# A change to a kernel

A Trainium2 kernel in Tile. Each change is traced through the code before it is run; then its result is given, and at the end why.

## The inputs

From the reference program:

~~~python
D_MODEL = 1024
BATCH = 1
SEQ = 1024
DEPTH = 1
GRID_W = 64
CTX_LEN = 256
ATT_HEADS = 16
ATT_KV_HEADS = 4
ATT_HEAD_DIM = 64
ATT_GROUP = ATT_HEADS // ATT_KV_HEADS
WINDOW = 128
ATT_BLOCK = 128
ROPE_BASE = 10000.0
ATT_SCALE = ATT_HEAD_DIM ** -0.5
ML_HEADS = 4
ML_QK_DIM = 128
ML_V_DIM = 256
ML_CHUNK = 128
D_FF = 2816
CONV_W = 3
EPS = 1e-6
NEG_INF = -1e30
ATT_Q_W = ATT_HEADS * ATT_HEAD_DIM
ATT_KV_W = ATT_KV_HEADS * ATT_HEAD_DIM
ML_QK_W = ML_HEADS * ML_QK_DIM
ML_V_W = ML_HEADS * ML_V_DIM
ML_GATE_W = 2 * 2 * ML_HEADS
IN_SPLITS = (ATT_Q_W, ATT_KV_W, ATT_KV_W, ML_QK_W, ML_QK_W, ML_V_W, ML_V_W, ML_GATE_W, D_MODEL, D_MODEL)
IN_W = ATT_Q_W + 2 * ATT_KV_W + 2 * ML_QK_W + 2 * ML_V_W + ML_GATE_W + 2 * D_MODEL
kernel_name = "hybrid_mlstm_swa_dit_layer"
_drawn_inputs = setup_inputs
def setup_inputs(seed: int = 0) -> dict:
    key = jax.random.key(seed)
    ks = jax.random.split(key, 24)
    f32 = jnp.float32
    def nrm(k, shape, scale):
        return jax.random.normal(k, shape, f32) * scale
    gate_offset = jnp.array([0.0, 3.0], f32).reshape(1, 1, 2, 1)
    return {
        "x": nrm(ks[0], (BATCH, SEQ, D_MODEL), 1.0),
        "c": nrm(ks[1], (BATCH, D_MODEL), 1.0),
        "ctx": nrm(ks[2], (BATCH, CTX_LEN, D_MODEL), 1.0),
        "c_ctx": nrm(ks[3], (D_MODEL,), 1.0),
        "w_mod": nrm(ks[4], (DEPTH, D_MODEL, 6 * D_MODEL), 0.5 * D_MODEL ** -0.5),
        "b_mod": nrm(ks[5], (DEPTH, 6 * D_MODEL), 0.02),
        "norm1_w": 1.0 + nrm(ks[6], (DEPTH, D_MODEL), 0.02),
        "w_in": nrm(ks[7], (DEPTH, D_MODEL, IN_W), D_MODEL ** -0.5),
        "q_norm_w": 1.0 + nrm(ks[8], (DEPTH, ATT_HEAD_DIM), 0.02),
        "k_norm_w": 1.0 + nrm(ks[9], (DEPTH, ATT_HEAD_DIM), 0.02),
        "attn_sink": nrm(ks[10], (DEPTH, ATT_HEADS), 0.5),
        "ml_gate_b": gate_offset + nrm(ks[11], (DEPTH, 2, 2, ML_HEADS), 0.3),
        "ml_norm_w": 1.0 + nrm(ks[12], (DEPTH, ML_V_W), 0.02),
        "w_branch_att": nrm(ks[13], (DEPTH, ATT_Q_W, D_MODEL), ATT_Q_W ** -0.5),
        "w_branch_ml": nrm(ks[14], (DEPTH, ML_V_W, D_MODEL), ML_V_W ** -0.5),
        "w_out": nrm(ks[15], (DEPTH, D_MODEL, D_MODEL), D_MODEL ** -0.5),
        "norm2_w": 1.0 + nrm(ks[16], (DEPTH, D_MODEL), 0.02),
        "w_up": nrm(ks[17], (DEPTH, D_MODEL, 2 * D_FF), D_MODEL ** -0.5),
        "conv_w": nrm(ks[18], (DEPTH, CONV_W, 2 * D_FF), CONV_W ** -0.5),
        "conv_b": nrm(ks[19], (DEPTH, 2 * D_FF), 0.02),
        "w_down": nrm(ks[20], (DEPTH, D_FF, D_MODEL), D_FF ** -0.5),
    }
def setup_inputs(seed=0):
    import zlib
    import numpy as np
    out = dict(_drawn_inputs(seed))
    spreads = {}
    factors = {'ctx': 4.151,
     'b_mod': 2.872,
     'norm1_w': 8.0,
     'q_norm_w': 8.0,
     'k_norm_w': 8.0,
     'attn_sink': 8.0,
     'ml_norm_w': 33.067,
     'norm2_w': 8.0,
     'conv_b': 8.0}
    for name, (base, spread) in spreads.items():
        noise = np.random.default_rng([zlib.crc32(name.encode()), seed]).standard_normal(out[name].shape)
        drawn = base * np.exp(spread * noise) if base else spread * noise
        out[name] = jnp.asarray(drawn.astype(out[name].dtype))
    for name, factor in factors.items():
        out[name] = (out[name] * factor).astype(out[name].dtype)
    return out
~~~

## The kernel

This version passes the check below. Parts that the changes do not touch are left out, as marked.

~~~python
import math
from contextlib import ExitStack
import concourse.bass as bass
import concourse.tile as tile
from concourse import mybir
from concourse._compat import with_exitstack
F32 = mybir.dt.float32
F32R = mybir.dt.float32r
AF = mybir.ActivationFunctionType
ALU = mybir.AluOpType
AX = mybir.AxisListType
PSUM = bass.MemoryType.PSUM
DRAM = bass.MemoryType.DRAM
P = 128
D = 1024
L = 1024
NCTX = 256
NT = NCTX + L
KT = D // P
NB = L // P
NCB = NCTX // P
NBLK = NT // P
HD = 64
NKV = 4
GRP = 4
MLH = 4
DQK = 128
DV = 256
DVA = 258
# ... lines 30 to 35 left out
def copy_act(nc, out, in_, scale=1.0):
    nc.scalar.activation(out, in_, AF.Copy, scale=scale)
def split_from(nc, hi, lo, src, eng="v"):
    copy_act(nc, hi, src)
    (nc.vector if eng == "v" else nc.gpsimd).tensor_tensor(lo, src, hi.bitcast(F32), op=ALU.subtract)
class Weights:
    def __init__(self, nc, tc, ctx, width, bufs, raw_bufs, name):
        self.nc = nc
        self.W = width
        self.name = name
        self.n = 0
        self.rp = ctx.enter_context(tc.tile_pool(name=f"{name}_raw", bufs=raw_bufs, reuse_waits="tile"))
        self.hp = ctx.enter_context(tc.tile_pool(name=f"{name}_h", bufs=bufs, reuse_waits="tile"))
        self.lp = ctx.enter_context(tc.tile_pool(name=f"{name}_l", bufs=bufs, reuse_waits="tile"))
    def pair(self, src, n, mul=None):
# ... lines 51 to 53 left out
        raw = self.rp.tile([P, 2, self.W], F32, tag="raw", name=f"{self.name}r{i}")[:, :, :n]
# ... lines 55 to 58 left out
        lo = self.lp.tile([P, 2, self.W], F32R, tag="l", name=f"{self.name}l{i}")[:, :, :n]
        split_from(nc, h, lo, raw)
        return h, lo
    def load(self, src, n):
        out = []
        for k2 in range(KT // 2):
            h, lo = self.pair(src[:, 2 * k2 : 2 * k2 + 2, :], n)
            for j in range(2):
                out.append((h[:, j], lo[:, j]))
        return out
def mm3(nc, ps, lhs, rhs, ls, rs, start=True, stop=True):
    n = len(lhs)
    for i in range(n):
        lh, ll = lhs[i]
        rh, rl = rhs[i]
        nc.tensor.matmul(ps, lh[:, ls], rh[:, rs], start=start and i == 0, stop=False)
        nc.tensor.matmul(ps, lh[:, ls], rl[:, rs], start=False, stop=False)
        nc.tensor.matmul(ps, ll[:, ls], rh[:, rs], start=False, stop=stop and i == n - 1)
def sl(a, n):
    return slice(a, a + n)
@with_exitstack
def layer_kernel(ctx: ExitStack, tc: tile.TileContext, A: dict, out: bass.AP, dbg=None):
    nc = tc.nc
    dbg = dbg or {}
    cp = ctx.enter_context(tc.tile_pool(name="cp", bufs=1, reuse_waits="tile"))
    dr = ctx.enter_context(tc.tile_pool(name="dr", bufs=1, space=DRAM, reuse_waits="tile"))
    ident = cp.tile([P, P], F32, name="ident")
# ... lines 86 to 88 left out
    attT_d = dr.tile([2, D, L], F32, name="attT_d")
    mlT_d = dr.tile([D, L], F32, name="mlT_d")
    sga_d = dr.tile([D, L], F32, name="sga_d")
    sgm_d = dr.tile([D, L], F32, name="sgm_d")
    vecT = cp.tile([P, 256], F32, name="vecT")
# ... lines 94 to 96 left out
    hp = ph1.enter_context(tc.tile_pool(name="hTp", bufs=1, reuse_waits="tile"))
    hH = [hp.tile([P, L], F32R, name=f"hH{k}") for k in range(KT)]
    hL = [hp.tile([P, L], F32R, name=f"hL{k}") for k in range(KT)]
    hT = list(zip(hH, hL))
    gtile = hp.tile([P, NBLK, 16], F32, name="gtile")
    gb = hp.tile([P, 16], F32, name="gb")
    rq = hp.tile([P, NB, 16], F32, name="rq")
# ... lines 104 to 123 stand in the diff
    mk_d = dr.tile([2, MLH * DQK, L], F32, name="mk_d")
    mkf_d = dr.tile([MLH * DQK, L], F32, name="mkf_d")
# ... lines 126 to 132 stand in the diff
        open_banks()
# ... lines 134 to 145 stand in the diff
        stage_tail(E, st)
    psx.close()
# ... lines 148 to 153 stand in the diff
        wp = st.enter_context(tc.tile_pool(name="stw", bufs=2, reuse_waits="tile"))
        xp = st.enter_context(tc.tile_pool(name="stx", bufs=5, reuse_waits="tile"))
        rows = sp.tile([P, 2, P], F32, name="vrows")
        nc.sync.dma_start(rows, A["vecs"].rearrange("(a p) c -> p a c", p=P))
        pv = tp_tile("pv")
# ... lines 159 to 161 left out
        sil = sp.tile([P, KT, 2], F32, name="sil")
# ... lines 163 to 177 left out
        pm0 = s_tile("pm0")
        pm = [pm0[:2, 0:512], pm0[:2, 512:1024], mm_tile("pm2")[:2], mm_tile("pm3")[:2]]
        xc = []
# ... lines 181 to 187 stand in the diff
                    sil[:, k],
                    w[:, (n % 2) * 512 : (n % 2 + 1) * 512],
                    start=k == 0,
# ... lines 191 to 198 left out
        for k2 in range(KT // 2):
            pt = tp_tile(f"xct{k2}")
            for j in range(2):
                for c in range(NCB):
                    k = 2 * k2 + j
                    nc.tensor.transpose(
# ... lines 205 to 211 stand in the diff
                copy_act(nc, dst, pm[n])
            else:
                nc.vector.tensor_copy(dst, pm[n])
# ... lines 215 to 266 left out
        for c in range(NCB):
# ... lines 268 to 281 left out
            for i, src in enumerate((kk, kl)):
                pt = tp_tile(f"kct{c}_{i}")
# ... lines 284 to 286 left out
                copy_act(nc, kct, pt)
                nc.sync.dma_start(E.kc_d[:, :, i, c * P : (c + 1) * P], kct.bitcast(F32).rearrange("p (h t) -> p h t", h=NKV))
        wvc = wts.load(A["w_vc"], 256)
# ... lines 290 to 299 stand in the diff
            if i % 2 == 0:
                latents(i // 2, xs if i == 0 else [load_norm(NCB + 4 + c) for c in range(4)])
            w = wts.load(A["w_cx"][i], 388)
# ... lines 303 to 325 stand in the diff
    with ExitStack() as st:
        tp = st.enter_context(tc.tile_pool(name="chT", bufs=1, reuse_waits="tile"))
        T = [[tp.tile([P, 1024], F32R, name=f"T{n}{x}{k}") for x in "hl"] for k in range(H) for n in ("13", "42")]
        T13, T42 = T[0::2], T[1::2]
        rawp = st.enter_context(tc.tile_pool(name="chr", bufs=2, reuse_waits="tile"))
        op4p = st.enter_context(tc.tile_pool(name="cho", bufs=8, reuse_waits="tile"))
        op2p = st.enter_context(tc.tile_pool(name="chq", bufs=3, reuse_waits="tile"))
# ... lines 333 to 339 stand in the diff
            return op2p.tile([P, 512], dt, tag="o2", name="c" + name)
        def bank(tag, n):
            return ps.tile([P, 512], F32, tag=tag, name="c" + n)
# ... lines 343 to 349 left out
        U = Units(
# ... lines 351 to 353 left out
        def sums(k):
            top, bot = op4(f"ft{k}", F32), op4(f"fb{k}", F32)
            nc.sync.dma_start(top, E.h_d[k * P : (k + 1) * P])
            nc.sync.dma_start(bot, E.h_d[(k + H) * P : (k + H + 1) * P])
            tt = nc.vector.tensor_tensor
            tt(top[:, t0], top[:, t1], top[:, t0], op=ALU.subtract)
            tt(top[:, t1], bot[:, t1], top[:, t1], op=ALU.subtract)
            tt(bot[:, t1], bot[:, t1], top[:, t0], op=ALU.subtract)
# ... lines 362 to 370 stand in the diff
            return rp.tile([P, 512], F32R, tag="pr", name=name, bufs=4)
        def store_split(src, dst, nm):
            hi, lo = pr(f"{nm}h"), pr(f"{nm}l")
# ... lines 374 to 411 left out
        def done(j, kind, i, us):
# ... lines 413 to 418 left out
            for c, u in enumerate(us):
                c += 2 * i
                r = sl(c * P, P)
                if kind in ("mk", "mq"):
# ... lines 423 to 425 left out
                    d = E.mk_d if kind == "mk" else E.mq_d
                    for t in range(2):
                        ts = sl(t * 512, 512)
# ... lines 429 to 490 stand in the diff
        for r in range(2):
            nc.sync.dma_start(K[r * HD : (r + 1) * HD, :, :L].bitcast(F32), E.k_d[g].rearrange("x i d t -> (i d) x t"))
        nc.sync.dma_start(K[:, :, L:].bitcast(F32), E.kc_d[:, g])
        V = kp.tile([P, NK, P], F32R, tag="V", name=f"V{g}")
# ... lines 495 to 498 left out
        nc.sync.dma_start(q.bitcast(F32), E.q_d[g].rearrange("h x i d t -> (x i d) h t")[:, :, t * 512 : (t + 1) * 512])
    def scores(g, b):
        n = f"{g}_{b}"
# ... lines 502 to 524 stand in the diff
            )
            Ps.append(pm)
        nc.gpsimd.tensor_tensor(st4[:, 8:12], st4[:, 0:4], sink[:, 4 * g : 4 * g + 4], op=ALU.add)
        nc.scalar.activation(st4[:, 8:12], st4[:, 8:12], AF.Exp)
        nc.gpsimd.tensor_tensor(st4[:, 8:12], st4[:, 8:12], st4[:, 4:8], op=ALU.add)
        nc.vector.reciprocal(st4[:, 12:16], st4[:, 8:12])
        for h in range(4):
            nc.gpsimd.tensor_scalar(Ps[h][:, :W], Ps[h][:, :W], st4[:, 12 + h : 13 + h], 1.0, op0=ALU.mult, op1=ALU.mult)
        S3[(g, b)] = (Ps, b0, b1)
# ... lines 534 to 546 stand in the diff
            v = G[g][1][:, vb]
            nc.tensor.matmul(po, v, ph, start=kb == 0, stop=False)
            nc.tensor.matmul(po, v, plo, start=False, stop=kb == nk - 1)
        o2 = wp.tile([P, 512], F32, tag="o2", name=f"o2{n}", bufs=2)
        copy_act(nc, o2, po)
        for i in range(2):
            nc.sync.dma_start(
# ... lines 554 to 584 stand in the diff
            if b == 0:
                load_q(g, 1)
# ... lines 587 to 599 stand in the diff
    mp = st.enter_context(tc.tile_pool(name="ml1", bufs=1, reuse_waits="tile"))
    ml = Ctx()
    zz = mp.tile([P, P], F32, name="zz")
# ... lines 603 to 606 left out
    def gate_math():
        with ExitStack() as sg:
            gp = sg.enter_context(tc.tile_pool(name="gt", bufs=1, reuse_waits="tile"))
# ... lines 610 to 706 left out
    ml.mp, ml.GC, ml.gate_math = mp, GC, gate_math
    return ml
def stage_mlstm(E, st, ml):
    nc, tc, A, ident, expo, hT, dr = E.nc, E.tc, E.A, E.ident, E.expo, E.hT, E.dr
    mm_tile, tp_tile, s_tile, mlT_d, gtile = E.mm_tile, E.tp_tile, E.s_tile, E.mlT_d, E.gtile
# ... lines 712 to 718 stand in the diff
    nc.sync.dma_start(mlmask, A["mlmask"])
    ones2 = mp.tile([P, 4], F32, name="ones2")
    nc.gpsimd.memset(ones2, 0.0)
    nc.gpsimd.memset(ones2[:, 0:1], 1.0)
    def b512(name):
        return wp.tile([P, 512], F32R, tag="b512", name=name, bufs=15)
    H = {}
    def orders(h):
# ... lines 727 to 739 stand in the diff
        nc.sync.dma_start(raw, E.mkf_d[rows])
        kc = kp.tile([P, NCB, DQK], F32, tag="kc", name=f"kc{h}")
        nc.sync.dma_start(kc, E.kx_d[:, :, rows].rearrange("c p d -> p c d"))
        ks, kT = [kc[:, c] for c in range(NCB)], []
        for t in range(2):
            hl = b512(f"kh{h}_{t}"), b512(f"kl{h}_{t}")
# ... lines 746 to 748 left out
            pt = E.tp_tile(f"kT{h}_{t}")
# ... lines 750 to 752 left out
            kb = kp.tile([P, 4, DQK], F32, tag="kb", name=f"kb{h}_{t}", bufs=4)
            copy_act(nc, kb.rearrange("p c d -> p (c d)"), pt)
            ks += [kb[:, c] for c in range(4)]
        H[h].update(k=ks, kT=kT)
    def load_q(h):
        qT = []
        for t in range(2):
            hl = b512(f"qh{h}_{t}"), b512(f"ql{h}_{t}")
            for x in range(2):
                nc.sync.dma_start(hl[x].bitcast(F32), E.mq_d[x, h * DQK : (h + 1) * DQK, t * 512 : (t + 1) * 512])
            qT.append(hl)
        H[h]["qT"] = qT
# ... lines 765 to 780 stand in the diff
        else:
            j = (NCB - 1 - c) if c < NCB else NCB + (NBLK - 1 - c)
        return d * 64 + h * NBLK + j
    def core(h):
# ... lines 785 to 815 left out
        def step(d, i, c, first):
# ... lines 817 to 838 left out
            if i < NBLK - 1:
# ... lines 840 to 853 left out
                if i >= NCB - 1:
                    ch = wp.tile([P, DVA], F32R, tag=f"CH{d}", name=f"CH{nm}", bufs=2)
                    cl = wp.tile([P, DVA], F32R, tag=f"CL{d}", name=f"CL{nm}", bufs=2)
                    split_from(nc, ch, cl, Cs[d])
# ... lines 858 to 863 stand in the diff
                seen.add(c)
        hd["hf"] = hf
    def readout(h):
        hf = H[h]["hf"]
        halves = (1, 0) if h % 2 == 0 else (0, 1)
        for t in halves:
            for c in range(4):
# ... lines 871 to 874 left out
                nc.scalar.activation(junk, x, AF.Square, accum_out=rr[:, 0:1])
                nc.gpsimd.tensor_scalar(rr[:, 0:1], rr[:, 0:1], 1.0 / DV, EPS, op0=ALU.mult, op1=ALU.add)
                nc.gpsimd.tensor_tensor(rr[:, 1:2], rr[:, 0:1], expo[:, 0:1], op=ALU.pow)
# ... lines 878 to 884 stand in the diff
                    nc.tensor.transpose(pt[:, c * P : (c + 1) * P], hf[:, 4 * t + c, v * P : (v + 1) * P], ident)
                nc.vector.scalar_tensor_tensor(
                    o, pt, mlw[:, 2 * h + v : 2 * h + v + 1], o, op0=ALU.mult, op1=ALU.mult
                )
                nc.sync.dma_start(mlT_d[r0 : r0 + P, t * 512 : (t + 1) * 512], o)
    wp = st.enter_context(tc.tile_pool(name="mlw", bufs=2, reuse_waits="tile"))
# ... lines 891 to 901 left out
def stage_tail(E, st):
    nc, tc, A, ident, expo, vecT, dr, out, dbg = E.nc, E.tc, E.A, E.ident, E.expo, E.vecT, E.dr, E.out, E.dbg
    attT_d, mlT_d, sga_d, sgm_d = E.attT_d, E.mlT_d, E.sga_d, E.sgm_d
    mm_tile, tp_tile, s_tile = E.mm_tile, E.tp_tile, E.s_tile
    V_N2, V_BM, V_CB, V_CW = 24, 32, 80, 124
    tp1 = st.enter_context(tc.tile_pool(name="tl1", bufs=1, reuse_waits="tile"))
    sX, sA = ExitStack(), ExitStack()
    rawp = st.enter_context(tc.tile_pool(name="ffr", bufs=2, reuse_waits="tile"))
    op4p = st.enter_context(tc.tile_pool(name="ffo", bufs=10, reuse_waits="tile"))
    op2p = st.enter_context(tc.tile_pool(name="ffq", bufs=4, reuse_waits="tile"))
    xts = [sX.enter_context(tc.tile_pool(name=f"xt{i}", bufs=8, reuse_waits="tile")) for i in range(7)]
# ... lines 913 to 917 left out
    def load_w(src, nm, gate=None):
        out = []
        for k4 in range(2):
            raw = rawp.tile([P, 4, 512], F32, tag="raw", name=f"{nm}r{k4}")
# ... lines 922 to 933 left out
    mp = sM.enter_context(tc.tile_pool(name="tlm", bufs=1, reuse_waits="tile"))
# ... lines 935 to 941 left out
    def load_T(src, nm, pools):
        r = [[], []]
        for t in range(2):
            for k in range(KT):
                raw = op2(f"{nm}r{k}_{t}", F32)
# ... lines 947 to 951 left out
                hl = [x512(f"{nm}{x}{k}_{t}", pool=pools[t][k // 4]) for x in "hl"]
                split_from(nc, hl[0], hl[1], raw)
                r[t].append(hl)
        return r
# ... lines 956 to 971 stand in the diff
                nc.tensor.matmul(ps, ones, rows[:, n * 512 : (n + 1) * 512], start=True, stop=True)
                nc.vector.tensor_tensor(dst[:, n * 512 : (n + 1) * 512], ps, bb[:, n * 512 : (n + 1) * 512], op=ALU.add)
        else:
            ps = mm_tile(f"ms{q}")
            for k in range(KT):
                nc.tensor.matmul(ps[:, k : k + 1], rows[:, k * P : (k + 1) * P], ones[:, 0:1], start=True, stop=True)
            b0 = V_BM + (2 + q) * KT
            nc.vector.tensor_tensor(m2[:, q - 1], ps[:, :KT], vecT[:, b0 : b0 + KT], op=ALU.add)
    aT = load_T([attT_d[0], attT_d[1]], "aT", ((0, 1), (2, 6)))
    for n in range(2):
# ... lines 982 to 988 stand in the diff
                sg = mp.tile([P, 512], F32, tag="sg", name=f"sga{n}_{c}_{t}", bufs=3)
                r0 = n * 512 + c * P
# ... lines 991 to 998 stand in the diff
    yT = [[None] * KT, [None] * KT]
    for n in range(2):
# ... lines 1001 to 1016 left out
    accp = sA.enter_context(tc.tile_pool(name="accp", bufs=8, side="right", reuse_waits="tile"))
    acc = [None] * NB
    for b in (4, 5, 6, 7, 0, 1, 2, 3):
        acc[b] = accp.tile([P, D], F32, tag="a", name=f"acc{b}")
# ... lines 1021 to 1023 left out
        ps = mm_tile(f"op{n}_{b}")
        mm3(nc, ps, yT[b // 4], w, sl((b % 4) * P, P), sl(0, 512))
        half = acc[b][:, n * 512 : (n + 1) * 512]
        nc.vector.tensor_tensor(half, ps, half, op=ALU.add)
# ... lines 1028 to 1036 left out
    def scale(b, dst=None):
        nc.vector.tensor_scalar(acc[b] if dst is None else dst, acc[b], RS[b][:, 3:4], None, op0=ALU.mult)
    H = KT // 2
    B = {}
    homes = dict(b11=5, b21=6, t2=4, t1=0, b22=1, t3=2, t4=3)
    def put(m, k, src, s=slice(0, 512)):
# ... lines 1043 to 1046 left out
        nc.scalar.activation(f, pt, AF.Identity, bias=m2[:, 0, k : k + 1], scale=m2[:, 1, k : k + 1])
# ... lines 1048 to 1060 left out
        pt = tp_tile(f"x2p{g}_{k}")
# ... lines 1062 to 1080 left out
    psc = E.psx_s
    U = Units(
# ... lines 1083 to 1085 left out
    )
    w = load_w(A["w_o"][0], "wo0", g1b[:, 0:512])
    for b in (4, 5, 6, 7, 0, 1, 2, 3):
        project(0, b, w)
    w = load_w(A["w_o"][1], "wo1", g1b[:, 512:1024])
    E.psx_s.close()
    psc = st.enter_context(tc.tile_pool(name="ps_c", bufs=2, space=PSUM, reuse_waits="tile"))
    E.c_tile = lambda n: psc.tile([P, 512], F32, tag="C", name=n)
    for b in range(4):
        project(1, b, w)
        square(b)
    xs = [(x512(f"xna{b}", F32, 4), x512(f"xnb{b}", F32, 4)) for b in range(4)]
    for b in range(4):
# ... lines 1099 to 1141 left out
    E.__dict__.update(xm_d=xm_d, g2b=g2b, sA=sA, sX=sX, x512=x512, rawp=rawp, op4=op4, op2=op2, accp=accp, U=U)
    stage_ffn(E, st)
def product(nc, ps, lhs, rhs, start, stop=True):
# ... lines 1145 to 1147 left out
        nc.tensor.matmul(ps, lh, rh, start=start and i == 0, stop=False, skip_group_check=True)
        nc.tensor.matmul(ps, lh, rl, start=False, stop=False, skip_group_check=True)
        nc.tensor.matmul(ps, ll, rh, start=False, stop=stop and i == n - 1, skip_group_check=True)
class Units:
    def __init__(self, nc, src, raw, op4, op2, bank, out, B):
        self.nc, self.src, self.raw, self.op4, self.op2, self.bank, self.out, self.B = nc, src, raw, op4, op2, bank, out, B
        self.raws, self.R1, self.mid, self.S, self.Q = {}, {}, {}, {}, {}
# ... lines 1155 to 1165 left out
        self.raws[j] = raw = self.raw(f"ur{j}")
# ... lines 1167 to 1181 left out
    def first(self, j):
        self.first_mm(j)
        self.first_ev(j)
    def prep(self, j):
        raw, t = self.raws[j], self.nc.vector.tensor_tensor
# ... lines 1187 to 1190 left out
        self.S[j] = s12
        self.Q[j] = [self.pair(j, "q1", self.op4, s12)]
    def prep2(self, j):
        raw, t = self.raws.pop(j), self.nc.vector.tensor_tensor
# ... lines 1195 to 1220 left out
def stage_ffn(E, st):
    nc, tc, A, vecT, dr, out = E.nc, E.tc, E.A, E.vecT, E.dr, E.out
    xm_d, g2b, U, ur = E.xm_d, E.g2b, E.U, E.accp
# ... lines 1224 to 1250 left out
        raw = rawp.tile([P, 2, D], F32, tag="raw", name=f"dr{t}_{i}")
# ... lines 1252 to 1272 left out
    sA.close()
    NI = NFC // 2
    dx = st.enter_context(tc.tile_pool(name="ffx", bufs=4, side="right", reuse_waits="tile"))
    TAIL = 3
    for t in range(2):
        xm = [dx.tile([P, D], F32, tag="xm", name=f"xm{t}_{c}") for c in range(4)]
        banks = [E.c_tile, E.c_tile, E.tp_tile, E.tp_tile, E.tp_tile, E.mm_tile, E.mm_tile, E.mm_tile]
        ps = [[banks[2 * c + n](f"dn{t}_{c}_{n}") for n in range(2)] for c in range(4)]
        ops = []
        for i in range(NI):
            if t + i > 0:
                fr = dx.tile([P, 2, 512], F32, tag="fr", name=f"fr{t}_{i}", bufs=3)
                ready = operands(t, i, f_tile(fr, t, i), w_tile(t, i), E.x512)
# ... lines 1286 to 1305 left out
def host_arrays(inp):
# ... lines 1307 to 1309 left out
    def pk(w):
        return np.ascontiguousarray(w.reshape(-1, P, w.shape[1]).transpose(1, 0, 2))
# ... lines 1312 to 1320 left out
    wm = f["w_mod"][0]
# ... lines 1322 to 1326 left out
    aq, ak, av = wi[:, 0:1024], wi[:, 1024:1280], wi[:, 1280:1536]
    mq, mk, mv, mo = wi[:, 1536:2048], wi[:, 2048:2560], wi[:, 2560:3584], wi[:, 3584:4608]
    mg, ga, gm = wi[:, 4608:4624], wi[:, 4624:5648], wi[:, 5648:6672]
    a["w_kc"], a["w_vc"] = pk(ak), pk(av)
    cat = lambda *w: pk(np.concatenate(w, axis=1))
    a["w_v"] = cat(av, mg)
    cx = np.concatenate([mk, mv, mg], axis=1)
    a["w_cx"] = np.stack([pk(cx[:, i * 388 : (i + 1) * 388]) for i in range(4)])
# ... lines 1335 to 1341 stand in the diff
    a["w_ba"], a["w_bm"], a["w_o"] = halves(f["w_branch_att"][0]), halves(f["w_branch_ml"][0]), halves(f["w_out"][0])
    wu = f["w_up"][0]
    a["w_up"] = np.stack(
# ... lines 1345 to 1348 left out
    a["qkw"] = np.stack([np.tile(w[0].reshape(2, 32)[i], 4) for w in (f["q_norm_w"], f["k_norm_w"]) for i in range(2)], axis=1)
# ... lines 1350 to 1355 left out
    a["ropeT"] = np.stack([np.tile(r.T, (4, 1)) for r in (np.cos(ang), np.sin(ang))]).astype(np.float32)
    a["blk"] = np.kron(np.eye(4), np.ones((32, 32))).astype(np.float32)
    i = np.arange(P)
# ... lines 1359 to 1366 stand in the diff
    return {k: np.ascontiguousarray(v) for k, v in a.items()}
def kernel(**inputs):
    import numpy as np
# ... lines 1370 to 1373 left out
    A = {
# ... lines 1375 to 1382 left out
~~~

## The check

Each version is built for the chip and then run in the instruction-level simulator with its race detector on. The run must end, and the outputs must be finite and agree with the reference within bounds. A version can fail by a data race, a semaphore race, a deadlock, NaN or inf, wrong values, a read of memory that it has not written, or a refusal by the build. The simulator fills memory that was never written with NaN and refuses most reads of bytes that still belong to an earlier tile. Tile gives a tile its slot at its first write; tiles of one tag take their slots in the order in which the code first writes them, while other ready work may be reordered; a deadlock over slots is found when the kernel is built.

## Change 1, to the kernel above

~~~diff
--- before.py
+++ after.py
@@ -104,20 +104,18 @@
     psx = ExitStack()
     psx_s = ExitStack()
     def open_banks():
-        ps1 = psx.enter_context(tc.tile_pool(name="ps_mm", bufs=3, space=PSUM, reuse_waits="tile"))
+        ps1 = psx.enter_context(tc.tile_pool(name="ps_mm", bufs=2, space=PSUM, reuse_waits="tile"))
         pst = psx.enter_context(tc.tile_pool(name="ps_tp", bufs=3, space=PSUM, reuse_waits="tile"))
         pss = psx_s.enter_context(tc.tile_pool(name="ps_s", bufs=1, space=PSUM, reuse_waits="tile"))
         E.mm_tile = lambda name: ps1.tile([P, 512], F32, tag="mm", name=name)
         E.tp_tile = lambda name: pst.tile([P, 512], F32, tag="tp", name=name)
-        E.s_tile = lambda name: pss.tile([P, 1024], F32, tag="s", name=name)
+        E.s_tile = lambda name: pss.tile([P, 1536], F32, tag="s", name=name)
     kx_d = dr.tile([NCB, P, MLH * DQK], F32, name="kx_d")
-    vx_d = dr.tile([NCB, P, MLH * DV], F32, name="vx_d")
-    m2_d = dr.tile([4, P, D], F32, name="m2_d")
     q_d = dr.tile([NKV, GRP, 2, 2, 32, L], F32, name="q_d")
     k_d = dr.tile([NKV, 2, 2, 32, L], F32, name="k_d")
     kc_d = dr.tile([P, NKV, 2, NCTX], F32, name="kc_d")
     v_d = dr.tile([P, NKV, NCB + NB, P], F32, name="v_d")
-    mv_d = dr.tile([P, NB, MLH * DV], F32, name="mv_d")
+    mv_d = dr.tile([P, 2, NCB + NB, MLH * DV], F32, name="mv_d")
     h_d = dr.tile([D, L], F32, name="h_d")
     mo_d = dr.tile([D, L], F32, name="mo_d")
     mq_d = dr.tile([2, MLH * DQK, L], F32, name="mq_d")
@@ -126,7 +124,7 @@
     E = Ctx()
     E.__dict__.update(
         nc=nc, tc=tc, A=A, ident=ident, expo=expo, vecT=vecT, mods=mods, hT=hT, gtile=gtile, gb=gb, dr=dr, out=out,
-        attT_d=attT_d, psx_s=psx_s, mlT_d=mlT_d, sga_d=sga_d, sgm_d=sgm_d, kx_d=kx_d, vx_d=vx_d, m2_d=m2_d, dbg=dbg,
+        attT_d=attT_d, psx_s=psx_s, mlT_d=mlT_d, sga_d=sga_d, sgm_d=sgm_d, kx_d=kx_d, dbg=dbg,
         h_d=h_d, mo_d=mo_d, mq_d=mq_d, mk_d=mk_d, mkf_d=mkf_d, q_d=q_d, k_d=k_d, kc_d=kc_d, v_d=v_d, mv_d=mv_d, rq=rq,
     )
     with ExitStack() as st:
@@ -134,12 +132,13 @@
         stage_startup(E)
         psx_s.close()
         psx.close()
-    stage_channel(E)
+    sF = stage_channel(E)
     open_banks()
     with ExitStack() as st:
         ml = mlstm_setup(E, st)
         with ExitStack() as sa:
             stage_attention(E, sa, ml)
+        sF.close()
         stage_mlstm(E, st, ml)
     ph1.close()
     with ExitStack() as st:
@@ -148,6 +147,10 @@
 def stage_startup(E):
     nc, tc, A, ident, expo, vecT, mods = E.nc, E.tc, E.A, E.ident, E.expo, E.vecT, E.mods
     mm_tile, tp_tile, s_tile = E.mm_tile, E.tp_tile, E.s_tile
+    E.sVw = ExitStack()
+    vp = E.sVw.enter_context(tc.tile_pool(name="wvp", bufs=1, side="right", reuse_waits="tile"))
+    vw = [vp.tile([P, KT, 272], F32R, name=f"wv{x}") for x in "hl"]
+    E.w_v = [(vw[0][:, k], vw[1][:, k]) for k in range(KT)]
     with ExitStack() as st:
         wts = Weights(nc, tc, st, 400, 5, 2, "w1")
         sp = st.enter_context(tc.tile_pool(name="st1", bufs=1, reuse_waits="tile"))
@@ -181,7 +184,7 @@
         for k in range(KT):
             for n in range(4):
                 if n % 2 == 0:
-                    w = wp.tile([P, 1024], F32, tag="wm", name=f"wm{k}_{n}", bufs=6)
+                    w = wp.tile([P, 1024], F32, tag="wm", name=f"wm{k}_{n}", bufs=5)
                     nc.sync.dma_start(w, A["w_modA"][:, k, n * 512 : n * 512 + 1024])
                 nc.tensor.matmul(
                     pm[n],
@@ -205,7 +208,7 @@
                         pt[:, (2 * j + c) * P : (2 * j + c + 1) * P], xc[c][:, k * P : (k + 1) * P], ident
                     )
             nc.vector.tensor_copy(xcT[:, 2 * k2 : 2 * k2 + 2], pt.rearrange("p (k t) -> p k t", k=2))
-        mrow = [wp.tile([P, 1024], F32, tag="wm", name=f"mrow{i}", bufs=6)[:2] for i in range(2)]
+        mrow = [wp.tile([P, 1024], F32, tag="wm", name=f"mrow{i}", bufs=5)[:2] for i in range(2)]
         for n in range(4):
             dst = mrow[n // 2][:, (n % 2) * 512 : (n % 2 + 1) * 512]
             if n % 2:
@@ -290,10 +293,11 @@
         pvc = both("pvc", wvc, 256)
         def values(ps, b):
             v4 = ps[:, :256].rearrange("p (h d) -> p h d", d=HD)
-            vt = wp.tile([P, NKV, P], F32R, tag="vt", name=f"vt{b}", bufs=2)
+            vt = vp.tile([P, NKV, P], F32R, tag="vt", name=f"vt{b}", bufs=2)
             copy_act(nc, vt[:, :, 0:HD], v4)
             nc.vector.tensor_tensor(vt[:, :, HD:P], v4, vt[:, :, 0:HD].bitcast(F32), op=ALU.subtract)
             nc.sync.dma_start(E.v_d[:, :, b], vt.bitcast(F32))
+        E.values = values
         for c in range(NCB):
             values(pvc[c], c)
         for i in range(4):
@@ -303,23 +307,24 @@
             pcx = both(f"cx{i}_", w, 388)
             for c in range(NCB):
                 ps = pcx[c]
-                kvx = wp.tile([P, 388], F32, tag="kvx", name=f"kvx{i}_{c}", bufs=3)
+                kvx = wp.tile([P, 388], F32, tag="kvx", name=f"kvx{i}_{c}", bufs=2)
                 a, z = i * 388, (i + 1) * 388
                 mk, mv = min(max(512 - a, 0), 388), min(1536 - a, 388)
                 if mk > 0:
                     copy_act(nc, kvx[:, :mk], ps[:, :mk], scale=DQK ** -0.5)
                     nc.sync.dma_start(E.kx_d[c][:, a : a + mk], kvx[:, :mk])
                 if mk < mv:
-                    nc.vector.tensor_copy(kvx[:, mk:mv], ps[:, mk:mv])
-                    nc.sync.dma_start(E.vx_d[c][:, a + mk - 512 : a + mv - 512], kvx[:, mk:mv])
+                    n = mv - mk
+                    hl = [wp.tile([P, 388], F32R, tag=f"vx{x}", name=f"vx{x}{i}_{c}", bufs=1)[:, :n] for x in "hl"]
+                    split_from(nc, *hl, ps[:, mk:mv])
+                    for x in range(2):
+                        nc.sync.dma_start(E.mv_d[:, x, c, a + mk - 512 : a + mv - 512], hl[x].bitcast(F32))
                 if mv < 388:
                     nc.vector.tensor_tensor(E.gtile[:, c], ps[:, mv:388], E.gb, op=ALU.add)
-        w = wts.load(A["w_v"], 272)
-        for b in range(NB):
-            ps = mm_tile(f"pv{b}")
-            mm3(nc, ps[:, :272], E.hT, w, sl(b * P, P), sl(0, 272))
-            nc.vector.tensor_tensor(E.gtile[:, NCB + b], ps[:, 256:272], E.gb, op=ALU.add)
-            values(ps, NCB + b)
+        for k2 in range(KT // 2):
+            raw = wts.rp.tile([P, 2, 400], F32, tag="raw", name=f"wvr{k2}")[:, :, :272]
+            nc.sync.dma_start(raw, A["w_v"][:, 2 * k2 : 2 * k2 + 2])
+            split_from(nc, *[x[:, 2 * k2 : 2 * k2 + 2] for x in vw], raw)
 def stage_channel(E):
     nc, tc, A, hT, vecT, expo, ident = E.nc, E.tc, E.A, E.hT, E.vecT, E.expo, E.ident
     H = KT // 2
@@ -333,7 +338,6 @@
         up = st.enter_context(tc.tile_pool(name="chu", bufs=3, reuse_waits="tile"))
         ps = st.enter_context(tc.tile_pool(name="ps_c", bufs=2, space=PSUM, reuse_waits="tile"))
         s1 = ExitStack()
-        rp = s1.enter_context(tc.tile_pool(name="chp", bufs=1, reuse_waits="tile"))
         def op4(name, dt=F32R):
             return op4p.tile([P, 1024], dt, tag="o4", name="c" + name)
         def op2(name, dt=F32R):
@@ -362,9 +366,6 @@
             tt(bot[:, t0], bot[:, t0], bot[:, t1], op=ALU.subtract)
             split_from(nc, *T42[k], bot)
             split_from(nc, *T13[k], top)
-        cos, sin = rp.tile([P, L], F32, name="cosT"), rp.tile([P, L], F32, name="sinT")
-        blk = rp.tile([P, P], F32, name="blk")
-        qkw = rp.tile([P, 4], F32, name="qkw")
         def pf(name):
             return rp.tile([P, 512], F32, tag="pf", name=name, bufs=4)
         def pr(name):
@@ -429,62 +430,65 @@
                         store_split(u[:, ts], lambda x: d[x, r, ts], f"{kind}{c}{t}")
                 else:
                     nc.scalar.activation(u, u, AF.Sigmoid)
-                    nc.sync.dma_start(dict(mo=E.mo_d, ga=E.sga_d, gm=E.sgm_d)[kind][r], u)
-        M2 = {}
-        def mod2(n):
-            q, k = n // KT, n % KT
-            w = mp.tile([P, 512], F32, tag="wmb", name=f"wmb{n}", bufs=4)
-            nc.sync.dma_start(w, A["w_modB"][q][:, k])
-            if k == 0:
-                M2[q] = mp.tile([P, 512], F32, tag="macc", name=f"macc{q}", bufs=2)
-                nc.vector.tensor_scalar(M2[q], w, sil[:, 0:1], None, op0=ALU.mult)
-            else:
-                nc.vector.scalar_tensor_tensor(M2[q], w, sil[:, k : k + 1], M2[q], op0=ALU.mult, op1=ALU.add)
-            if k == KT - 1:
-                nc.sync.dma_start(E.m2_d[q // 2][:, (q % 2) * 512 : (q % 2 + 1) * 512], M2[q])
+                    nc.sync.dma_start(dict(mo=E.mo_d, ga=E.sga_d)[kind][r], u)
+        def values(b):
+            pv = bank("X", f"pv{b}")
+            mm3(nc, pv[:, :272], hT, E.w_v, sl(b * P, P), sl(0, 272))
+            nc.vector.tensor_tensor(E.gtile[:, NCB + b], pv[:, 256:272], E.gb, op=ALU.add)
+            E.values(pv, NCB + b)
         U.lead(0)
-        sums(0)
         U.lead(1)
-        sums(1)
-        U.first(0)
-        U.first(1)
-        sums(2)
-        sums(3)
+        for k in range(H):
+            sums(k)
+            values(2 * k)
+            values(2 * k + 1)
+        E.sVw.close()
+        rp = s1.enter_context(tc.tile_pool(name="chp", bufs=1, side="right", reuse_waits="tile"))
+        cos, sin = rp.tile([P, L], F32, name="cosT"), rp.tile([P, L], F32, name="sinT")
+        blk = rp.tile([P, P], F32, name="blk")
+        qkw = rp.tile([P, 4], F32, name="qkw")
         nc.sync.dma_start(cos, A["ropeT"][0])
         nc.sync.dma_start(sin, A["ropeT"][1])
         nc.sync.dma_start(blk, A["blk"])
         nc.sync.dma_start(qkw, A["qkw"])
-        NU, NS = len(CH_UNITS), 9
+        U.first(0)
+        U.first(1)
+        sF = ExitStack()
         for j, (kind, i) in enumerate(CH_UNITS):
             if j > 1:
                 U.lead(j)
                 U.first(j)
             done(j, kind, i, U.rest(j))
-            if j == NS - 1:
+            if j == 8:
                 s1.close()
-                mp = st.enter_context(tc.tile_pool(name="chm", bufs=1, reuse_waits="tile"))
-                sil = mp.tile([P, KT], F32, name="sil2")
-                nc.scalar.activation(sil, vecT[:, 0:8], AF.Silu)
-            if j >= NS:
-                for n in range(6 * (j - NS), min(6 * (j - NS + 1), 64)):
-                    mod2(n)
+                E.fw0 = sF.enter_context(tc.tile_pool(name="fw0", bufs=1, side="right", reuse_waits="tile"))
+            if j == len(CH_UNITS) - 3:
+                E.w_f0 = filler_weights(E, E.fw0, 0)
+        return sF
+def filler_weights(E, pool, h):
+    nc = E.nc
+    hi, lo = [pool.tile([P, KT, DV], F32R, tag=x, name=f"wv{x}{h}") for x in "hl"]
+    for k4 in range(2):
+        raw = pool.tile([P, 4, DV], F32, tag="r", name=f"wvr{h}_{k4}")
+        nc.sync.dma_start(raw, E.A["w_mv"][h][:, 4 * k4 : 4 * k4 + 4])
+        split_from(nc, hi[:, 4 * k4 : 4 * k4 + 4], lo[:, 4 * k4 : 4 * k4 + 4], raw)
+    return [(hi[:, k], lo[:, k]) for k in range(KT)]
 CH_UNITS = [
     ("k", 0), ("q", 0), ("mk", 0), ("q", 1), ("mk", 1), ("q", 2), ("mq", 0), ("q", 3), ("mq", 1),
-    *[(m, i) for m in ("mo", "ga", "gm") for i in range(4)],
+    *[(m, i) for m in ("mo", "ga") for i in range(4)],
 ]
 def stage_attention(E, st, ml):
     nc, tc, A, ident, hT = E.nc, E.tc, E.A, E.ident, E.hT
     mm_tile, tp_tile, s_tile, attT_d, rq = E.mm_tile, E.tp_tile, E.s_tile, E.attT_d, E.rq
     NK = NCB + NB
     mk = st.enter_context(tc.tile_pool(name="atm", bufs=1, reuse_waits="tile"))
-    maskA = mk.tile([P, 640], F32, name="maskA")
-    mask7 = mk.tile([P, 512], F32, name="mask7")
+    masks = mk.tile([P, 12 * P], F32, name="masks")
     nsink = mk.tile([P, 16], F32, name="nsink")
     sink = mk.tile([P, 16], F32, name="sink")
     kp = st.enter_context(tc.tile_pool(name="atk", bufs=2, reuse_waits="tile"))
     wp = st.enter_context(tc.tile_pool(name="atw", bufs=2, reuse_waits="tile"))
     pp = st.enter_context(tc.tile_pool(name="atp", bufs=4, reuse_waits="tile"))
-    fw = st.enter_context(tc.tile_pool(name="atf", bufs=2, reuse_waits="tile"))
+    fw = st.enter_context(tc.tile_pool(name="atf", bufs=1, reuse_waits="tile"))
     G, Q, S3, FW = {}, {}, {}, {}
     def load_kv(g):
         K = kp.tile([P, 2, L + NCTX], F32R, tag="K", name=f"K{g}")
@@ -502,23 +506,23 @@
         b0, b1 = max(b - 1, 0), min(b + 2, NB)
         nl = (b1 - b0) * P
         W = nl + NCTX
-        off = 512 - nl
-        mask = maskA[:, 128:640] if b == 0 else (mask7 if b == NB - 1 else maskA)
+        m0 = ((3, 1) if b == 0 else (0, 5) if b == NB - 1 else (7, 5))
         K = G[g][0]
         st4 = wp.tile([P, 16], F32, tag="st", name=f"st{n}", bufs=6)
         Ps = []
         for h in range(4):
-            ps = s_tile(f"s{n}_{h}")
             q = Q[(g, b // 4)][:, h, (b % 4) * P : (b % 4 + 1) * P]
+            lat, cx = (512 - nl, 512) if h % 2 == 0 else (1024, 768)
+            off = min(lat, cx)
             for r in range(2):
-                nc.tensor.matmul(ps[:, off:512], q, K[:, r, b0 * P : b1 * P], start=r == 0, stop=r == 1)
+                nc.tensor.matmul(S[:, lat : lat + nl], q, K[:, r, b0 * P : b1 * P], start=r == 0, stop=r == 1)
             for r in range(2):
-                nc.tensor.matmul(ps[:, 512 : 512 + NCTX], q, K[:, r, L:], start=r == 0, stop=r == 1)
-            pm = pp.tile([P, 640], F32, tag="P", name=f"P{n}_{h}", bufs=12)
+                nc.tensor.matmul(S[:, cx : cx + NCTX], q, K[:, r, L:], start=r == 0, stop=r == 1)
+            pm = pp.tile([P, 640], F32, tag="P", name=f"P{n}_{h}", bufs=10)
             hh = 4 * g + h
             nc.vector.tensor_tensor_reduce(
-                pm[:, :W], ps[:, off : off + W], mask[:, :W], scale=rq[:, b, hh : hh + 1], scalar=nsink[:, hh : hh + 1],
-                op0=ALU.add, op1=ALU.min, accum_out=st4[:, h : h + 1],
+                pm[:, :W], S[:, off : off + W], masks[:, m0[h % 2] * P : m0[h % 2] * P + W], scale=rq[:, b, hh : hh + 1],
+                scalar=nsink[:, hh : hh + 1], op0=ALU.add, op1=ALU.min, accum_out=st4[:, h : h + 1],
             )
             nc.scalar.activation(
                 pm[:, :W], pm[:, :W], AF.Exp, bias=st4[:, h : h + 1], scale=-1.0, accum_out=st4[:, 4 + h : 5 + h]
@@ -534,13 +538,15 @@
     def pv(g, b):
         n = f"{g}_{b}"
         Ps, b0, b1 = S3.pop((g, b))
+        nl = b1 - b0
         blocks = [NCB + i for i in range(b0, b1)] + list(range(NCB))
         nk = len(blocks)
         po = mm_tile(f"po{n}")
         for kb, vb in enumerate(blocks):
             pt = tp_tile(f"pt{n}_{kb}")
             for h in range(4):
-                nc.tensor.transpose(pt[:, h * P : (h + 1) * P], Ps[h][:, kb * P : (kb + 1) * P], ident)
+                o = (kb if h % 2 == 0 else (kb + NCB) % nk) * P
+                nc.tensor.transpose(pt[:, h * P : (h + 1) * P], Ps[h][:, o : o + P], ident)
             ph = pp.tile([P, 512], F32R, tag="ph", name=f"ph{n}_{kb}", bufs=3)
             plo = pp.tile([P, 512], F32R, tag="pl", name=f"pl{n}_{kb}", bufs=3)
             split_from(nc, ph, plo, pt)
@@ -554,31 +560,25 @@
                 attT_d[i, g * 256 : (g + 1) * 256, b * P : (b + 1) * P].rearrange("(h d) t -> d h t", d=HD),
                 o2[i * HD : (i + 1) * HD].rearrange("d (h t) -> d h t", h=4),
             )
-    def filler_w(h):
-        hi, lo = [fw.tile([P, KT, DV], F32R, tag=x, name=f"wv{x}{h}") for x in "hl"]
-        for k4 in range(2):
-            raw = fw.tile([P, 4, DV], F32, tag="r", name=f"wvr{h}_{k4}")
-            nc.sync.dma_start(raw, A["w_mv"][h][:, 4 * k4 : 4 * k4 + 4])
-            split_from(nc, hi[:, 4 * k4 : 4 * k4 + 4], lo[:, 4 * k4 : 4 * k4 + 4], raw)
-        FW[h] = [(hi[:, k], lo[:, k]) for k in range(KT)]
     def filler(n):
         h, b = n // NB, n % NB
         ps = mm_tile(f"kv{n}")
         mm3(nc, ps[:, :DV], hT, FW[h], sl(b * P, P), sl(0, DV))
-        o = fw.tile([P, DV], F32, tag="fo", name=f"fo{n}")
-        copy_act(nc, o, ps[:, :DV])
-        nc.sync.dma_start(E.mv_d[:, b, h * DV : (h + 1) * DV], o)
-        if b == 3 and h + 1 < MLH:
-            filler_w(h + 1)
-    filler_w(0)
+        hl = [fw.tile([P, DV], F32R, tag=f"fo{x}", name=f"fo{x}{n}", bufs=2) for x in "hl"]
+        split_from(nc, *hl, ps[:, :DV])
+        for x in range(2):
+            nc.sync.dma_start(E.mv_d[:, x, NCB + b, h * DV : (h + 1) * DV], hl[x].bitcast(F32))
+        if b == 1 and h + 1 < MLH:
+            FW[h + 1] = filler_weights(E, E.fw0 if h % 2 else fw, h + 1)
+    S = s_tile("S")
+    FW[0] = E.w_f0
     load_kv(0)
     load_q(0, 0)
     nc.sync.dma_start(sink, A["sink"].to_broadcast([P, 16]))
-    nc.sync.dma_start(maskA, A["maskA"])
-    nc.sync.dma_start(mask7, A["mask7"])
+    nc.sync.dma_start(masks, A["masks"])
     nc.gpsimd.tensor_scalar(nsink, sink, -1.0, 1.0, op0=ALU.mult, op1=ALU.mult)
     seq = [(g, b) for g in range(NKV) for b in range(NB)]
-    N = len(seq)
+    N, done = len(seq), 0
     for n in range(N + 2):
         if n < N:
             g, b = seq[n]
@@ -587,13 +587,19 @@
             if b == 4 and g + 1 < NKV:
                 load_kv(g + 1)
                 load_q(g + 1, 0)
-            scores(g, b)
         if 0 <= n - 2 < N:
             pv(*seq[n - 2])
         if n < N:
-            filler(n)
+            scores(*seq[n])
+        todo = min(2 * n + 2, 8 + max(n - 3, 0) * 20 // 28)
+        while done < todo:
+            filler(done)
+            done += 1
         if n == 2:
             ml.gate_math()
+    while done < 32:
+        filler(done)
+        done += 1
 def mlstm_setup(E, st):
     nc, tc, A, ident, dr, gtile = E.nc, E.tc, E.A, E.ident, E.dr, E.gtile
     tp_tile = E.tp_tile
@@ -712,7 +718,7 @@
     GC = ml.GC
     mp = st.enter_context(tc.tile_pool(name="ml2", bufs=1, reuse_waits="tile"))
     kp = st.enter_context(tc.tile_pool(name="mlk", bufs=2, reuse_waits="tile"))
-    vp = st.enter_context(tc.tile_pool(name="mlv", bufs=14, reuse_waits="tile"))
+    vp = st.enter_context(tc.tile_pool(name="mlv", bufs=5, reuse_waits="tile"))
     mlw = mp.tile([P, 2 * MLH], F32, name="mlw")
     nc.sync.dma_start(mlw, A["ml_norm_w"])
     mlmask = mp.tile([P, 2, P], F32, name="mlmask")
@@ -727,13 +733,6 @@
         f = list(range(NBLK))
         bk = [1, 0] + list(range(NBLK - 1, NCB - 1, -1))
         return [(0, f), (1, bk)] if h % 2 == 0 else [(1, bk), (0, f)]
-    def v_tiles(h, j, src):
-        vh = vp.tile([P, DVA], F32R, tag="VH", name=f"VH{h}_{j}")
-        vl = vp.tile([P, DVA], F32R, tag="VL", name=f"VL{h}_{j}")
-        nc.gpsimd.tensor_copy(vh[:, DV:DVA], ones2[:, 0:2])
-        nc.gpsimd.tensor_copy(vl[:, DV:DVA], ones2[:, 2:4])
-        split_from(nc, vh[:, 0:DV], vl[:, 0:DV], src)
-        return vh, vl
     def load_k(h):
         rows = sl(h * DQK, DQK)
         raw = wp.tile([P, L], F32, tag="qk", name=f"kr{h}", bufs=2)
@@ -765,16 +764,31 @@
     def load_v(h):
         vs = [None] * NBLK
         hs = sl(h * DV, DV)
-        raws = {}
-        for j in orders(h)[0][1]:
-            t = (j - NCB) // 4 if j >= NCB else -1
-            if t not in raws:
-                n = NCB if t < 0 else 4
-                raws[t] = kp.tile([P, 4, DV], F32, tag="vr", name=f"vr{h}_{t}", bufs=3)
-                src = E.vx_d[:, :, hs].rearrange("c p d -> p c d") if t < 0 else E.mv_d[:, 4 * t : 4 * t + 4, hs]
-                nc.sync.dma_start(raws[t][:, :n], src)
-            vs[j] = v_tiles(h, j, raws[t][:, j if t < 0 else (j - NCB) % 4])
+        groups = ((0, NCB), (NCB, NCB + 4), (NCB + 4, NBLK))
+        for a, z in groups if h % 2 == 0 else (groups[0], groups[2], groups[1]):
+            hl = [vp.tile([P, 4, DVA], F32R, tag=f"V{x}", name=f"V{x}{h}_{a}") for x in "HL"]
+            for x in range(2):
+                o = ones2[:, None, 2 * x : 2 * x + 2].to_broadcast([P, z - a, 2])
+                nc.gpsimd.tensor_copy(hl[x][:, : z - a, DV:DVA], o)
+                nc.sync.dma_start(hl[x][:, : z - a, 0:DV].bitcast(F32), E.mv_d[:, x, a:z, hs])
+            for j in range(a, z):
+                vs[j] = hl[0][:, j - a], hl[1][:, j - a]
         H[h] = dict(V=vs)
+    fp = st.enter_context(tc.tile_pool(name="mlf", bufs=2, reuse_waits="tile"))
+    FW = {}
+    def filler(n):
+        c, t = n // 2, n % 2
+        if t == 0:
+            raw = fp.tile([P, KT, P], F32, tag="fr", name=f"fr{c}", bufs=1)
+            nc.sync.dma_start(raw, A["w_gm"][c])
+            hl = [fp.tile([P, KT, P], F32R, tag=f"f{x}", name=f"f{x}{c}") for x in "hl"]
+            split_from(nc, *hl, raw)
+            FW[c] = [(hl[0][:, k], hl[1][:, k]) for k in range(KT)]
+        ps = mm_tile(f"g{n}")
+        mm3(nc, ps, FW[c], hT, sl(0, P), sl(t * 512, 512))
+        o = fp.tile([P, 512], F32, tag="fo", name=f"fo{n}")
+        nc.scalar.activation(o, ps, AF.Sigmoid)
+        nc.sync.dma_start(E.sgm_d[c * P : (c + 1) * P, t * 512 : (t + 1) * 512], o)
     def rowidx(d, h, c):
         if d == 0:
             j = c
@@ -858,6 +872,8 @@
                     CHL[d] = (ch, cl)
         seen = set()
         for i in range(NBLK):
+            if i % 3 == 1 or i == 9:
+                filler(4 * h + (i // 3))
             for d, order in orders(h):
                 c = order[i]
                 step(d, i, c, c not in seen)
@@ -878,7 +894,7 @@
                 nc.gpsimd.tensor_scalar(x, x, rr[:, 1:2], 1.0, op0=ALU.mult, op1=ALU.mult)
             for v in range(2):
                 r0 = h * DV + v * P
-                o = wp.tile([P, 512], F32, tag="mo", name=f"mo{h}_{t}_{v}", bufs=3)
+                o = wp.tile([P, 512], F32, tag="mo", name=f"mo{h}_{t}_{v}", bufs=2)
                 nc.sync.dma_start(o, E.mo_d[r0 : r0 + P, t * 512 : (t + 1) * 512])
                 pt = tp_tile(f"mt{h}_{t}_{v}")
                 for c in range(4):
@@ -956,16 +972,25 @@
     g1b = tp1.tile([P, D], F32, name="g1b")
     g2b = tp1.tile([P, D], F32, name="g2b")
     m2 = tp1.tile([P, 2, KT], F32, name="m2")
-    def mod_load(q):
-        rows = mp.tile([P, D], F32, tag="macc", name=f"macc{q}", bufs=2)
-        nc.sync.dma_start(rows, E.m2_d[q])
-        bb = None
+    sil = tp1.tile([P, KT], F32, name="sil2")
+    nc.scalar.activation(sil, vecT[:, 0:8], AF.Silu)
+    M2 = [None] * 4
+    def mod2(n):
+        q, k = n // (2 * KT), n % (2 * KT) // 2
+        if n % (2 * KT) == 0:
+            M2[q] = mp.tile([P, D], F32, tag="macc", name=f"macc{q}", bufs=2)
+        w = mp.tile([P, 512], F32, tag="wmod", name=f"wmb{n}", bufs=4)
+        nc.sync.dma_start(w, A["w_modB"][2 * q + n % 2][:, k])
+        acc = M2[q][:, (n % 2) * 512 : (n % 2 + 1) * 512]
+        if k == 0:
+            nc.vector.tensor_scalar(acc, w, sil[:, 0:1], None, op0=ALU.mult)
+        else:
+            nc.vector.scalar_tensor_tensor(acc, w, sil[:, k : k + 1], acc, op0=ALU.mult, op1=ALU.add)
+    def mod_row(q):
+        rows = M2[q]
         if q in (0, 3):
             bb = mp.tile([P, D], F32, tag="wmb", name=f"bb{q}", bufs=1)
             nc.sync.dma_start(bb, A["b_modG"][q // 3 : q // 3 + 1].to_broadcast([P, D]))
-        return rows, bb
-    def mod_row(q, rows, bb):
-        if q in (0, 3):
             dst = g1b if q == 0 else g2b
             for n in range(2):
                 ps = mm_tile(f"mg{q}_{n}")
@@ -982,7 +1007,6 @@
         w = load_w(A["w_ba"][n], f"wba{n}")
         for t in range(2):
             q = 2 * n + t
-            mr = mod_load(q)
             for c in range(4):
                 ps = mm_tile(f"ya{n}_{c}_{t}")
                 mm3(nc, ps, w, aT[t], sl(c * P, P), sl(0, 512))
@@ -991,8 +1015,11 @@
                 nc.sync.dma_start(sg, sga_d[r0 : r0 + P, t * 512 : (t + 1) * 512])
                 nc.vector.tensor_tensor(sg, ps, sg, op=ALU.mult)
                 nc.sync.dma_start(y1_d[r0 : r0 + P, t * 512 : (t + 1) * 512], sg)
-                if c == 2:
-                    mod_row(q, *mr)
+                for i in range(4):
+                    mod2(16 * q + 4 * c + i)
+                if c == 0 and q > 0:
+                    mod_row(q - 1)
+    mod_row(3)
     nc.vector.scalar_tensor_tensor(m2[:, 1], m2[:, 1], 1.0, vecT[:, V_N2 : V_N2 + KT], op0=ALU.add, op1=ALU.mult)
     nc.vector.tensor_scalar(m2[:, 1], m2[:, 1], float(D) ** 0.5, None, op0=ALU.mult)
     mT = load_T([mlT_d], "mT", ((3, 4), (5, 6)))
@@ -1335,7 +1362,8 @@
     a["w_mv"] = np.stack([pk(mv[:, h * 256 : (h + 1) * 256]) for h in range(4)])
     rot = lambda w: w.reshape(-1, 4, 2, 32).transpose(0, 2, 1, 3).reshape(-1, 256)
     unit = lambda w, i: w[:, i * 256 : (i + 1) * 256]
-    src = dict(q=aq, k=ak, mk=mk, mq=mq, mo=mo, ga=ga, gm=gm)
+    src = dict(q=aq, k=ak, mk=mk, mq=mq, mo=mo, ga=ga)
+    a["w_gm"] = np.stack([pk(gm[:, c * P : (c + 1) * P]) for c in range(8)])
     a["w_ch"] = np.stack([pk(rot(unit(src[m], i)) if m in "qk" else unit(src[m], i)) for m, i in CH_UNITS])
     def halves(w):
         return np.stack([pk(w[:, :512]), pk(w[:, 512:])])
@@ -1359,8 +1387,7 @@
     prev = np.where(i[None, :] >= i[:, None], 0.0, NEG)
     nxt = np.where(i[None, :] <= i[:, None], 0.0, NEG)
     z = np.zeros((P, P))
-    a["maskA"] = np.concatenate([prev, z, nxt, z, z], axis=1).astype(np.float32)
-    a["mask7"] = np.concatenate([prev, z, z, z], axis=1).astype(np.float32)
+    a["masks"] = np.concatenate([prev, z, z, z, nxt, z, z, prev, z, nxt, z, z], axis=1).astype(np.float32)
     fw = np.where(i[:, None] <= i[None, :], 0.0, NEG)
     bw = np.where(i[:, None] >= i[None, :], 0.0, NEG)
     a["mlmask"] = np.stack([fw, bw], axis=1).astype(np.float32)
~~~

### Trace

1. The hunks, in order.
- `open_banks`: `ps_mm` goes from 3 to 2 slots, and `s_tile` from 1024 to 1536 columns.
- DRAM: `vx_d` and `m2_d` go; `mv_d` becomes `[P, 2, NCB + NB, MLH * DV]`.
- Stage order: `sF` is returned by `stage_channel` and closed after attention.
- Startup: right-side pool `wvp`, `wm` bufs 5, `kvx` bufs 2, new tags `vxh`/`vxl`, and the latent V products move to the channel stage.
- Channel: `values(b)` on bank tag `X`, `rp` on the right side, `gm` units removed, `fw0` added.
- Attention: one tile `S`, one `masks` array, `P` bufs 10, filler output split into hi and lo.
- mLSTM: `load_v` reads split values; `filler` computes the `gm` gates.
- Tail: `mod2` and `mod_row` replace the `m2_d` round trip.
- Host: `w_gm` and `masks` are added.

2. PSUM sum while the banks are open. `ps_mm` is 2 banks, `ps_tp` 3, and `S` is 1536 × 4 = 6144 bytes, 3 banks. That makes 8, the count the Trainium skill gives per partition. The space fits.

3. Do the score matmuls cross a bank? For a middle block `nl` = 384. Even heads write 128..512 (bank 0) and 512..768 (bank 1). Odd heads write `cx` 768..1024 (bank 1) and `lat` 1024..1408 (bank 2). Each output stays in one bank. The odd `cx` start clears bits over bank 1, but the even head's group there is already closed, and the skill's PSUM page says that bits, not data, are cleared. Tile serialises two engines on one bank. The shared bank is sound.

4. Do the masks line up? The blocks are 0 prev, 1 z, 2 z, 3 z, 4 nxt, 5 z, 6 z, 7 prev, 8 z, 9 nxt, 10 z, 11 z. A middle even head starts at 7: prev, z, nxt, z, z. A middle odd head starts at 5: z, z, prev, z, nxt, with context first. For `b` = 0, even 3 gives z, nxt, z, z and odd 1 gives z, z, z, nxt. For `b` = 7, even 0 gives prev, z, z, z and odd 5 gives z, z, prev, z. In `pv`, the odd offset `(kb + NCB) % nk` maps latent 0 to block 2, and with `nk` = 5 the first context block (kb 3) to block 0. All agree.

5. Who writes `mv_d` before `load_v`? Context blocks 0..1 come from the startup split: for i = 1, `a` = 388, `mk` = 124, `mv` = 388, so columns 0..264 are written. For i = 3, `a` = 1164, `mv` = 372, so columns 652..1024 are written. Blocks 2..9 come from attention fillers 0..31, and the closing `while done < 32` completes them. The ones columns come from the `gpsimd.tensor_copy` in SBUF. Every byte has a writer.

6. Are the other indices complete? mLSTM `filler(4 * h + (i // 3))` runs at i = 1, 4, 7, 9, giving 0, 1, 2, 3, and up to 15 for h = 3: eight chunks by two halves of `sgm_d`. In the tail, `mod2` runs 0..63; q = 0 is complete before `mod_row(0)`, which follows four steps of q = 1, and two `macc` slots hold both rows. `FW[2]` reuses the `fw0` slots at filler 9, after fillers 0..7 have read `FW[0]`. These close.

7. Are the new operands legal? `split_from` on PSUM sources uses ScalarE and VectorE, and the new GpSimd copies touch SBUF only. `wvp` is closed after the eight `values` calls, before `rp` takes the right side; `s1` closes before `fw0` opens. The nesting is consistent. SBUF totals cannot be formed, since many widths stand in lines left out.

8. Which users of `mm_tile` need more than two at once? Startup holds `pm2` and `pm3`: two, which fits. Attention has `po` and one filler tile. The printed lines of mLSTM and `project` use one at a time.

9. The last user is `stage_ffn`, whose lines the diff leaves alone: `banks = [E.c_tile, E.c_tile, E.tp_tile, E.tp_tile, E.tp_tile, E.mm_tile, E.mm_tile, E.mm_tile]`. Is there a fresh `open_banks()` before the tail? The top level calls it once after `stage_channel`; then come `ph1.close()`, `stage_tail(E, st)` and only afterwards `psx.close()`. So the tail has the two-slot `ps_mm`. `psx_s.close()` frees 3 banks, but `psc` takes `bufs=2`. The slots for `ps[c][n]` are 2 + 3 + 2 = 7, against 8 tiles. Before the change they were 2 + 3 + 3 = 8.

10. Tile map for t = 0: banks index 5 is `dn0_2_1`, 6 is `dn0_3_0`, 7 is `dn0_3_1`, all of tag `mm`. The first two take both slots at their first matmuls. `dn0_3_1` needs one back at its own first write. A slot comes back after the last access of `dn0_2_1`, and that tile accumulates over `for i in range(NI)`. With D_FF = 2816 there are 22 chunks of 128, and NI = `NFC // 2` is taken as 11 on that count. The accumulation is therefore open until the eleventh pair.

11. Could the scheduler postpone all of `dn0_3_1` until the others finish? It may reorder ready work, so this is tested. Postponing keeps each pair's operands alive: the lhs values for the c = 3 columns, and the n = 1 half of the weights, hi and lo. Per pair that is 2 × 512 columns of values and 2 × 512 of weights, each twice: 8 × 2 KiB = 16 KiB per partition. Eleven pairs need 176 KiB, 88 tiles of `[P, 512]`. The `x512` pools printed are seven of 8, 56 tiles, if each tile is 512 wide. So a later pair's operands wait for slots held by unread earlier operands, those wait for `dn0_3_1`, and `dn0_3_1` waits for `dn0_2_1`, which waits for the later pair. The cycle is closed.

12. Could the left-out lines hide a release? The matmul and evacuation loop at 1286 to 1305 is not printed, and `TAIL = 3` suggests that the last pairs are ordered by bank. That leaves the first eight pairs running over all eight tiles, so it does not remove the shortage. The sum would hold if an earlier `mm` tile were finished before `dn0_3_1` is first written, for example by visiting one bank at a time over all pairs.

13. Weighing: the masks, scores, value rows and modulation rows close. The one finding is eight live accumulators on seven slots, certain on every schedule and met when the kernel is built, before any value is computed. The forecast is a slot deadlock in the down projection.

Verdict before the run: it deadlocks (chance of passing: 4 in 100).

### Result

The version deadlocked.

~~~text
DeadlockException: Deadlock detected!
Tile dn0_3_1_16887 (needed by I-16909, InstMatmult from kernel.py::1175) is waiting for a slot of tag 'mm' of pool 'ps_mm' (bufs=2); all of that tag's slots are held by dn0_2_1_16885, dn0_3_0_16886.
Tile dwh00_6_1_17334 (needed by I-17340, InstActivation from kernel.py::37) is waiting for a slot of tag 'x' of pool 'xt1' (bufs=8); all of that tag's slots are held by dfh0_2_0_17016, dfh0_6_1_17332, dfl0_2_0_17017, dfl0_6_1_17333, dwh10_1_1_16956, dwh10_6_0_17324, dwl10_1_1_16957, dwl10_6_0_17325.
Tile fr0_9_17500 (needed by I-17501, InstDMACopy from kernel.py::1275) is waiting for a slot of tag 'fr' of pool 'ffx' (bufs=3); all of that tag's slots are held by fr0_6_17316, fr0_7_17392, fr0_8_17472.
Tile xm1_0_17732 (needed by I-18304, InstDMACopy from kernel.py::1315) is waiting for a slot of tag 'xm' of pool 'ffx' (bufs=4); all of that tag's slots are held by xm0_0_16876, xm0_1_16877, xm0_2_16878, xm0_3_16879.
Tile dfh0_6_0_17320 (needed by I-17326, InstActivation from kernel.py::37) is waiting for a slot of tag 'x' of pool 'xt0' (bufs=8); all of that tag's slots are held by dfh0_1_0_16940, dfh0_1_1_16952, dfl0_1_0_16941, dfl0_1_1_16953, dwh10_1_0_16944, dwh10_5_1_17260, dwl10_1_0_16945, dwl10_5_1_17261.
Tile dr0_8_17474 (needed by I-17475, InstDMACopy from kernel.py::1279) is waiting for a slot of tag 'raw' of pool 'ffr' (bufs=2); all of that tag's slots are held by dr0_6_17318, dr0_7_17394.
Tile dwh00_7_0_17398 (needed by I-17404, InstActivation from kernel.py::37) is waiting for a slot of tag 'x' of pool 'xt2' (bufs=8); all of that tag's slots are held by dfh0_2_1_17028, dfh0_7_0_17396, dfl0_2_1_17029, dfl0_7_0_17397, dwh10_2_0_17020, dwh10_2_1_17032, dwl10_2_0_17021, dwl10_2_1_17033.
[cut]
~~~

## Trying a fix

Steps 9 and 10 of the trace found this. The first line names dn0_3_1, third of the mm tiles, waiting for ps_mm (bufs=2), held by dn0_2_1 and dn0_3_0. The repair can supply an eighth accumulator slot; step 9's unused third bank from psx_s.close() provides it.

~~~diff
--- before.py
+++ after.py
@@ -1117,5 +1117,5 @@
     w = load_w(A["w_o"][1], "wo1", g1b[:, 512:1024])
     E.psx_s.close()
-    psc = st.enter_context(tc.tile_pool(name="ps_c", bufs=2, space=PSUM, reuse_waits="tile"))
+    psc = st.enter_context(tc.tile_pool(name="ps_c", bufs=3, space=PSUM, reuse_waits="tile"))
     E.c_tile = lambda n: psc.tile([P, 512], F32, tag="C", name=n)
     for b in range(4):
@@ -1304,5 +1304,5 @@
     for t in range(2):
         xm = [dx.tile([P, D], F32, tag="xm", name=f"xm{t}_{c}") for c in range(4)]
-        banks = [E.c_tile, E.c_tile, E.tp_tile, E.tp_tile, E.tp_tile, E.mm_tile, E.mm_tile, E.mm_tile]
+        banks = [E.c_tile, E.c_tile, E.c_tile, E.tp_tile, E.tp_tile, E.tp_tile, E.mm_tile, E.mm_tile]
         ps = [[banks[2 * c + n](f"dn{t}_{c}_{n}") for n in range(2)] for c in range(4)]
         ops = []
~~~

The down projection gets 3 + 3 + 2 = 8 slots for 8 tiles, and PSUM stays at 8 banks, because the enlarged psc follows psx_s.close(). Attention keeps its three-bank S and two-slot ps_mm. The order of first writes within each tag is kept. The remaining risk is a value error or race that the build deadlock hid, in the score layout, split values or modulation rows. The trace's index checks make that less likely. Chance of passing: 86 in 100.

The patched version passed the check.

The passed run confirms that 3 + 3 + 2 = 8 slots end the deadlock, and that no hidden value error or race showed in the simulator; the patched version was not run on a chip. The patch cures the fault and adds no ordering. It keeps the whole change and gives up only the spare bank in the tail. The two edited lines were tested together. No other printed place needs mending.

## Why change 1 failed

Tiles of one tag that are open together need one slot each, and a slot comes back only after its tile's last use. Here all eight accumulators take part in the earlier pairs of the `i` loop, likely in all but the last `TAIL`; the loop that shows this is left out. Before the change, `ps_mm` with `bufs=3` covered the three `mm` entries of `banks`, and 2 + 3 + 3 matched the list tag by tag.

On a chip. The build stops while the instructions are being ordered, so no program exists and nothing reaches a chip.

The trace in hindsight. The forecast was right. Step 9 decided it with seven slots against eight tiles, and step 10 named the waiting tile and its holders.

Step 11's 88 tiles are an estimate over unprinted widths and operand order, so step 13's "certain on every schedule" was stronger than the printed lines allow. The message bears out the cycle in kind, with full `xt` pools. Steps 10 to 12 rest on left-out lines for `NFC` and the matmul loop; the result settles that these did not release a slot in time.

To carry over. When a change lowers the `bufs` of a shared PSUM pool, count for every later stage that still uses it how many tiles of that tag are open at once, including unchanged lists such as `banks`.
